# A change to a kernel

A Trainium2 kernel in raw Bass. Each change is traced through the code before it is run; then its result is given, and at the end why.

## The inputs

From the reference program:

~~~python
D_MODEL = 1024
BATCH = 1
SEQ = 128
DEPTH = 1
DEC_BATCH = 1
DEC_SEQ = 1024
PAST_LEN = 128
GRID_W = 64
H_A = 8
DK_A = 128
DV_A = 128
D_QK = H_A * DK_A
D_VA = H_A * DV_A
CHUNK = 64
CONV_K = 4
CONV_PAD_L = 2
D_B = 1024
NB_B = 8
BW_B = D_B // NB_B
LRU_C = 8.0
EPS = 1e-6
OFF_QKV = 2 * D_QK + D_VA
OFF_ZA = OFF_QKV + D_VA
OFF_XB = OFF_ZA + D_B
OFF_ZB = OFF_XB + D_B
IN_COLS = OFF_ZB + 4 * H_A
kernel_name = 'hybrid_gdn_rglru_prefix_diffusion_step'
~~~

The reference program's inputs, by name, type and shape:

~~~text
x_prompt: float32 [1, 128, 1024]
x_sample: float32 [1, 1024, 1024]
state_a_fwd: float32 [1, 1, 8, 128, 128]
state_a_bwd: float32 [1, 1, 8, 128, 128]
state_b_fwd: float32 [1, 1, 1024]
state_b_bwd: float32 [1, 1, 1024]
c: float32 [1, 1024]
c_ctx: float32 [1024]
norm_w: float32 [1, 1024]
w_mod: float32 [1, 1024, 3072]
b_mod: float32 [1, 3072]
w_in: float32 [1, 1024, 6176]
conv_a_w: float32 [1, 4, 3072]
conv_a_b: float32 [1, 3072]
a_log_fwd: float32 [1, 8]
dt_bias_fwd: float32 [1, 8]
a_log_bwd: float32 [1, 8]
dt_bias_bwd: float32 [1, 8]
onorm_a_w: float32 [1, 128]
conv_b_w: float32 [1, 4, 1024]
conv_b_b: float32 [1, 1024]
lru_wa_fwd: float32 [1, 8, 128, 128]
lru_ba_fwd: float32 [1, 1024]
lru_wx_fwd: float32 [1, 8, 128, 128]
lru_bx_fwd: float32 [1, 1024]
lru_lambda_fwd: float32 [1, 1024]
lru_wa_bwd: float32 [1, 8, 128, 128]
lru_ba_bwd: float32 [1, 1024]
lru_wx_bwd: float32 [1, 8, 128, 128]
lru_bx_bwd: float32 [1, 1024]
lru_lambda_bwd: float32 [1, 1024]
w_proj_a: float32 [1, 1024, 1024]
w_proj_b: float32 [1, 1024, 1024]
w_gate: float32 [1, 1024, 2048]
b_gate: float32 [1, 2048]
w_out: float32 [1, 1024, 1024]
final_norm_w: float32 [1024]
~~~

## The kernel

This version passes the check below. Parts that the changes do not touch are left out, as marked.

~~~python
from contextlib import ExitStack
import concourse.bass as bass
import numpy as np
from concourse import mybir
F32 = mybir.dt.float32
F32R = mybir.dt.float32r
ALU = mybir.AluOpType
ACT = mybir.ActivationFunctionType
AX = mybir.AxisListType
P = 128
D = 1024
KT = D // P
H = 8
CTX, LAT = 128, 1024
TOK = CTX + LAT
NT = TOK // P
TG = 3
NG = NT // TG
GW = TG * P
DIRS = 2
NI = NT * DIRS
# ... lines 22 to 24 left out
TAPS, PAD_L = 4, 2
GAP = TAPS - 1
RAW = PAD_L + CTX + GAP + LAT + 1
CONV = RAW - GAP
LAT0 = CTX + GAP
EPS = 1e-6
LRU_C = 8.0
PA_CONV = 0
PA_NORM = 120
PB = 128
PB_LRU = PB
PB_GATE = PB + 88
# ... lines 37 to 40 left out
GR_NEGCUM, GR_EXPCUM = range(2)
HT = H * NT
# ... lines 43 to 49 left out
NM = M_ONE + 1
class Resident:
    def __init__(self, nc, ctx):
        sb = lambda name, shape, dt=F32: ctx.enter_context(nc.sbuf_tensor(name, shape, dt))
        self.ident = sb("ident", [P, P + 1])
        self.par = sb("par", [P, 3 * P])
        with nc.sbuf_tensor("xt", [P, KT, TOK], F32) as self.xt:
            pass
        self.hhi = sb("h_hi", [P, KT, TOK], F32R)
        self.hlo = sb("h_lo", [P, KT, TOK], F32R)
        self.gates = None
        self.rate = sb("lru_rate", [P, 2, DIRS, H])
# ... lines 62 to 64 left out
class Shared:
    def __init__(self, nc, ctx):
        sb = lambda name, shape, dt=F32: ctx.enter_context(nc.sbuf_tensor(name, shape, dt))
        self.wst = sb("w", [P, 2, KT, P])
        self.whi = sb("w_hi", [P, 2, KT, P], F32R)
        self.wlo = sb("w_lo", [P, 2, KT, P], F32R)
        with nc.sbuf_tensor("o_w_hi4", [P, D], F32R) as self.hi4, nc.sbuf_tensor("o_w_lo4", [P, D], F32R) as self.lo4:
# ... lines 72 to 82 left out
    return ap.rearrange("p (j c) -> p j c", c=P)
def split_product(pe, out, hi, lo, rhi, rlo, k, last, stop=True):
# ... lines 85 to 93 stand in the diff
        return act.activation(rows[:, 1, g * GW:(g + 1) * GW], src[:, 0:GW], ACT.Copy)
    if g == 0:
        act.activation(rows[:, 0, PAD_L:PAD_L + CTX], src[:, 0:CTX], ACT.Copy)
# ... lines 97 to 103 left out
def front_stage(nc, R, A, oa, rows, decay_rows, gate_rows, W):
    with ExitStack() as ctx:
# ... lines 106 to 110 left out
        B = 32
        Q = P // B
        BB = B * B
        wst, whi, wlo, dt = W.wst[:, 0], W.whi, W.wlo, W.dt
        R.gates = sb("gates", [P, 5, DIRS, H, NT])
        k2 = sb("d_k", [P, 2, CONV])
        q2 = sb("d_q", [P, CONV])
# ... lines 118 to 123 stand in the diff
        w1 = sb("d_w1", [P, NI, P])
        w2 = sb("d_w2", [P, NI, P])
        kq = sb("d_kq", [P, NI, P])
        with nc.sbuf_tensor("wg_hi", [P, KT, 4 * H], F32R) as wghi, nc.sbuf_tensor("wg_lo", [P, KT, 4 * H], F32R) as wglo:
            pass
        qg = sb("d_qg", [P, DIRS, NT, P])
# ... lines 130 to 141 stand in the diff
        gam = qgf[:, 1184:1328].rearrange("p (d h t) -> p d h t", d=DIRS, h=H)
# ... lines 143 to 152 stand in the diff
        craw = sb("c_cols", [P, 2, KT])
        gain = sb("gain", [P, 2, KT])
        shift = sb("shift", [P, 2, KT])
        ss, ms, rstd = (sb(n, [P, NT]) for n in ("ss", "ms", "rstd"))
        dtb, alog, ea = (sb(n, [P, DIRS, H]) for n in ("dt_bias", "a_log", "exp_a_log"))
        lu, lw, ll, lr = (sb(n, [P, DIRS * H]) for n in ("lam_u", "lam_w", "lam_l", "lam_r"))
# ... lines 159 to 174 left out
        bank = [ctx.enter_context(nc.psum_tensor(f"db{i}", [P, 512], F32)) for i in range(8)]
# ... lines 176 to 180 left out
        row_of = lambda h, c: row[2 if h == H - 1 and c == 3 else (h + (2, 0, 1, 2)[c]) % 3]
        spans = lambda g: ((PAD_L, 0, CTX), (PAD_L + LAT0, CTX, GW)) if g == 0 else ((PAD_L + GAP + g * GW, 0, GW),)
# ... lines 183 to 186 left out
        S = {n: sem("d_" + n) for n in (
            "w_in", "w_hi", "w_lo",  "proj_mm", "proj_out", "clear", "taps", "tap0", "silu", "sq_q", "ssq_mm", "ssq",
            "kt", "ssk", "kn", "ssk4", "nc", "root", "kk", "u", "bf", "bb", "bin", "uz", "x_set", "sol", "t1", "t2",
# ... lines 190 to 197 stand in the diff
        ctx.callback(nc.all_engine_barrier)
        ctx.callback(lambda: nc.clear_and_free_semaphores(sems))
# ... lines 200 to 204 left out
        sources = [
# ... lines 206 to 215 left out
        ]
        small = [(dtb[:, 0, :], bcast("dt_bias_fwd")), (dtb[:, 1, :], bcast("dt_bias_bwd")),
# ... lines 218 to 224 stand in the diff
        PRE, PERW = 3, 4
        X1 = PRE + PERW * (H - 1) + 3
# ... lines 227 to 232 left out
        def low_done(eng, j):
            h, c = divmod(j - PRE, PERW)
            if j == X1:
                eng.wait_ge(S["w_lo"], PRE + 2 * H + 1)
            elif j < PRE or c < 2 or j == 0:
# ... lines 238 to 243 stand in the diff
            return bank[4 + d if level == 1 else (2 + 2 * d + p if level == 2 else 2 * d + p)]
        def mt_bank(n):
            return bank[(0, 1, 3)[n % NG]]
        @block.sync
        def _(sp):
            def load(j):
                if j:
                    low_done(sp, j - 1)
                sp.dma_start(wst[:, :, :], w_in[:, :, column_of[j]:column_of[j] + P]).then_inc(S["w_in"], 16)
            def decay_in(h):
                for d in range(DIRS):
                    src = decay_rows[GR_NEGCUM * DIRS + d, h * NT:(h + 1) * NT, :].rearrange("t p -> (t p)").unsqueeze(0)
                    sp.dma_start(dt[:, d * NT:(d + 1) * NT, :].rearrange("p t c -> p (t c)"),
                                 src.broadcast_to([P, NT * P])).then_inc(S["gr_in"], 16)
            def state_in(h):
                if h:
                    sp.wait_ge(S["ov"], h * STEPS * DIRS)
                for d, name in enumerate(("state_a_fwd", "state_a_bwd")):
                    sp.dma_start(state[:, d, :], A[name][0, 0, h]).then_inc(S["st_in"], 16)
# ... lines 263 to 265 left out
            def x_load(t):
                src = A["x_prompt"][0] if t == 0 else A["x_sample"][0, (t - 1) * P:t * P, :]
# ... lines 268 to 303 stand in the diff
            sp.wait_ge(S["dec_out"], 16)
            decay_in(0)
            def gate_rows_in(ks):
# ... lines 307 to 317 left out
            for h in range(H):
# ... lines 319 to 342 left out
                for d in range(DIRS):
                    src = decay_rows[GR_EXPCUM * DIRS + d, h * NT + 1:(h + 1) * NT, :].rearrange("t p -> (t p)")
# ... lines 345 to 366 left out
        def _(pool):
# ... lines 368 to 371 left out
            for t in range(NT):
                pool.wait_ge(S["x_sq"], t + 1)
                pool.tensor_scalar(ms[:, t:t + 1], ss[:, t:t + 1], 1.0 / D, EPS, ALU.mult, ALU.add).then_inc(S["x_ms"], 1)
                pool.wait_ge(S["x_ms"], t + 1)
                pool.tensor_tensor(rstd[:, t:t + 1], ms[:, t:t + 1], half[:, 0, t:t + 1], ALU.pow
                                   ).then_inc(S["x_rstd"], 1)
            for padded in row:
                pool.memset(padded[:, 0:PAD_L], 0.0)
                pool.memset(padded[:, PAD_L + CTX:PAD_L + CTX + GAP], 0.0)
# ... lines 381 to 388 stand in the diff
                    pool.wait_ge(S["gr_in"], (h + 1) * DIRS * 16)
                    pool.affine_select(out=dt[:, ds_, :], in_=dt[:, ds_, :], compare_op=ALU.is_ge, fill=1e30, base=0,
# ... lines 391 to 401 left out
            def clear_tail(h):
                pool.memset(temp[:, 0:BB].rearrange("p (b n) -> p b n", n=B)[:, :, NI:B], 0.0).then_inc(S["tz"], 1)
# ... lines 404 to 406 left out
            pool.wait_ge(S["x_t"], NT)
# ... lines 408 to 414 stand in the diff
            for h in range(H):
# ... lines 416 to 453 left out
        @block.scalar
# ... lines 455 to 468 stand in the diff
                act.wait_ge(S["proj_mm"], gi + 1)
                evacuate_lru(act, rows, bank[6 + gi % 2], q).then_inc(S["proj_out"], 1)
# ... lines 471 to 497 left out
            def first_tap(h, s):
                dst, c, src = (k2[:, h % 2, :], v2[:, :], q2[:, :])[s], QKV[s], row_of(h - 1, s)
                par = lambda a: R.par[:, PA_CONV + (a * 3 + c) * H + h:PA_CONV + (a * 3 + c) * H + h + 1]
# ... lines 501 to 509 left out
            def silu(h, s):
                act.wait_ge(S["taps"], order(h, s) + 1)
                dst = (k2[:, h % 2, :], v2[:, :], q2[:, :])[s]
                act.activation(dst, dst, ACT.Silu).then_inc(S["silu"], 1)
# ... lines 514 to 521 left out
            def branch_sums(h):
                act.wait_ge(S["ov"], (h + 1) * STEPS * DIRS)
                act.wait_ge(S["o0"], h + 1)
                for t in range(NT):
                    src = kacc[:, 0, :] if t == 0 else bank[(t - 1) // 4][:, (t - 1) % 4 * P:((t - 1) % 4 + 1) * P]
                    act.activation(cb_[:, t * P:(t + 1) * P], src, ACT.Square, accum_out=sso[:, t:t + 1]
                                   ).then_inc(S["osq"], 1)
            def branch_scale(h):
                act.wait_ge(S["ro"], h + 1)
                for t in range(NT):
                    src = kacc[:, 0, :] if t == 0 else bank[(t - 1) // 4][:, (t - 1) % 4 * P:((t - 1) % 4 + 1) * P]
# ... lines 533 to 541 left out
            def normalise(t):
                act.wait_ge(S["x_rstd"], t + 1)
                if t >= 2:
                    act.wait_ge(S["x_t"], t - 1)
                act.activation(xn[t % 2], x[t % NX], ACT.Copy, scale=rstd[:, t:t + 1]).then_inc(S["x_n"], 1)
            for t in range(NT):
                act.wait_ge(S[f"x{t % NX}"], 16 * (t // NX + 1))
                if t:
                    act.wait_ge(S["x_sq"], t)
# ... lines 551 to 575 stand in the diff
            act.wait_ge(S["gates_raw"], 2)
            act.activation(lu[:, :], lr[:, :], ACT.Exp, scale=-1.0).then_inc(S["act_exp"], 1)
            act.wait_ge(S["dve_w"], 2)
            act.activation(gl, gw, ACT.Ln).then_inc(S["act_ln"], 1)
            act.activation(ll[:, :], lw[:, :], ACT.Ln).then_inc(S["act_ln"], 1)
# ... lines 581 to 588 stand in the diff
            act.activation(flat(G_EXPCUM), bank[2][:, 0:NI * H], ACT.Exp).then_inc(S["cum_exp"], 1)
            act.wait_ge(S["cum_mm"], 2)
# ... lines 591 to 601 stand in the diff
            for n in range(NI):
# ... lines 603 to 655 left out
                def first_blocks(ns):
                    for b in range(2):
                        bs = slice(b * B, (b + 1) * B)
                        act.activation(w2[bs, ns, bs], amat[bs, :].rearrange("p (b n) -> p n b", n=B)[:, ns, :], ACT.Copy
                                       ).then_inc(S["w2c"], 1)
# ... lines 661 to 735 left out
        def _(pe):
            ident = R.ident[:, 0:P]
            ones = R.ident[:, P:P + 1]
            def project(j, g, ks=range(KT)):
                gi = j * NG + g
# ... lines 741 to 751 stand in the diff
            def turned(out, src, g):
                for t in range(TG * g, TG * (g + 1)):
                    mm = pe.transpose(out[:, t % TG * P:(t % TG + 1) * P], src(t), ident)
# ... lines 755 to 758 left out
                turned(out, lambda t: kacc[:, t, :], g).then_inc(S["ot"], 1)
# ... lines 760 to 775 stand in the diff
                        mm = pe.transpose(bank[4][:, j * P:(j + 1) * P], rows_in_[:, j, :], ident)
                    mm.then_inc(S["rows_t"], 1)
                if t:
                    pe.wait_ge(S["x_e"], t)
                pe.wait_ge(S["x_n"], t + 1)
                for k in range(KT):
# ... lines 782 to 823 stand in the diff
            tri_at = lambda m: tri[:, m * P:(m + 1) * P]
            sums = ((tri_at(M_TRIU), tri_at(M_TRIL)), (tri_at(M_STRIL), tri_at(M_STRIU)), (ones_, ones_))
            for n, pair in enumerate(sums):
                for d in range(DIRS):
# ... lines 828 to 843 stand in the diff
                key = lambda t: k2[:, h % 2, tile_at(t):tile_at(t) + P]
                query = lambda t: q2[:, tile_at(t):tile_at(t) + P]
                value = lambda t: v2[:, tile_at(t):tile_at(t) + P]
# ... lines 847 to 1004 left out
        def _(dve):
            n_own = [0]
            def link(ins):
                n_own[0] += 1
                ins.then_inc(S["own"], 1)
                dve.wait_ge(S["own"], n_own[0])
# ... lines 1011 to 1027 left out
            def lru_tap(a):
                par = lambda at: R.par[:, PB_LRU + at * H:PB_LRU + at * H + 1]
                if a == 0:
                    dve.wait_ge(S["proj_out"], (block_of(H - 1, 0) + 1) * NG)
                    dve.wait_ge(S["kqt"], H * NG * DIRS)
                    ins = dve.tensor_scalar(W.xc, rows[:, 0, 0:CONV], par(0), par(4), ALU.mult, ALU.add)
                else:
                    dve.wait_ge(S["tap_x"], a)
                    ins = dve.scalar_tensor_tensor(out=W.xc, in0=rows[:, 0, a:a + CONV], scalar=par(a), in1=W.xc,
# ... lines 1037 to 1049 left out
            def low(j):
                dve.wait_ge(S["w_hi"], j + 1)
                dve.tensor_tensor(wlo[:, j % 2], wst[:, :, :], whi[:, j % 2].bitcast(F32),
                                  ALU.subtract).then_inc(S["w_lod"], 1)
# ... lines 1054 to 1057 left out
            link(dve.scalar_tensor_tensor(out=sct[:, :], in0=sct[:, :], scalar=1.0,
                                          in1=craw[:, :, :].rearrange("p a k -> p (a k)"), op0=ALU.add, op1=ALU.mult))
# ... lines 1060 to 1067 stand in the diff
                    dve.tensor_scalar(R.par[:, PB + 40:PB + 72], R.par[:, PB + 40:PB + 72], 0.5, None, ALU.mult)
                    dve.tensor_scalar(R.par[:, B_SCALE:B_SCALE + KT], R.par[:, B_SCALE:B_SCALE + KT], 1.0, None, ALU.add)
                    link(dve.tensor_scalar(R.par[:, PB_GATE:PB_GATE + 16], R.par[:, PB_GATE:PB_GATE + 16], 0.5, None,
                                           ALU.mult))
                dve.wait_ge(S["x_t"], t + 1)
                for half_ in range(2):
# ... lines 1074 to 1092 stand in the diff
                dve.wait_ge(S["h_hi"], k + 1)
                dve.tensor_tensor(R.hlo[:, k, :], hf[:, k % 2, :], R.hhi[:, k, :].bitcast(F32), ALU.subtract
                                  ).then_inc(S["h_lo"], 1)
            for k in range(KT):
                if k >= 2:
                    dve.wait_ge(S["h_lo"], k - 1)
                for a, ts in ((0, slice(0, CTX)), (1, slice(CTX, TOK))):
# ... lines 1100 to 1109 stand in the diff
            for d in range(DIRS):
                ins = dve.tensor_tensor(gx[:, :, d, :], graw[:, :, 2 * d * H:(2 * d + 1) * H],
                                        dtb[:, d, :].unsqueeze(1).broadcast_to([P, NT, H]), ALU.add)
            link(ins)
            gxf = gx.rearrange("p t d h -> p (t d h)")
            lam = R.par[:, PB + 72:PB + 88]
# ... lines 1116 to 1120 left out
            dve.tensor_scalar(gw, gu, 1.0, None, ALU.add).then_inc(S["dve_w"], 1)
            dve.tensor_scalar(lw[:, :], lu[:, :], 1.0, None, ALU.add).then_inc(S["dve_w"], 1)
            link(dve.tensor_scalar(ea[:, :, :], ea[:, :, :], -1.0, None, ALU.mult))
            dve.wait_ge(S["dve_w"], 2)
            def softplus(out, u, w, r, ln, xx, sign):
                link(dve.reciprocal(r, w))
                link(dve.tensor_scalar(out, w, -1.0, None, ALU.add))
                link(dve.tensor_tensor(out, u, out, ALU.subtract))
                link(dve.tensor_tensor(out, out, r, ALU.mult))
                dve.wait_ge(S["act_ln"], 2)
                link(dve.tensor_tensor(out, out, ln, ALU.add))
                link(dve.tensor_scalar(r, xx, sign, 0.0, ALU.mult, ALU.max))
                link(dve.tensor_tensor(out, out, r, ALU.add))
            softplus(gt, gu, gw, gr, gl, gxf, 1.0)
            sp_ = gt.rearrange("p (t d h) -> p t d h", t=NT, d=DIRS)
            for d in range(DIRS):
                ins = dve.tensor_tensor(gam[:, d], sp_[:, :, d, :].rearrange("p t h -> p h t"),
                                        ea[:, d, :].unsqueeze(2).broadcast_to([P, H, NT]), ALU.mult)
            ins.then_inc(S["gates_raw"], 1)
            dve.wait_ge(S["act_th"], DIRS)
# ... lines 1141 to 1152 stand in the diff
                dve.wait_ge(S["ssq_mm"], h + 1)
                dve.tensor_scalar(ssq[:, h % 2, :], bank[5][:, 0:NT], P * EPS, P * EPS * EPS, ALU.mult,
                                  ALU.add).then_inc(S["ssq"], 1)
                dve.wait_ge(S["ssk"], (h + 1) * NT)
                dve.tensor_scalar(ssk4[:, :], ssk[:, :], EPS, None, ALU.add).then_inc(S["ssk4"], 1)
# ... lines 1158 to 1166 left out
                for g in range(NG):
                    dve.wait_ge(S["kk"], h * NG + g + 1)
                    for d in range(DIRS):
                        if g == 0:
                            dve.wait_ge(S["dexp"], h * NI + (d + 1) * NT)
                        for t in range(TG * g, TG * (g + 1)):
                            ins = dve.scalar_tensor_tensor(out=umat[:, d * NT + t, :],
# ... lines 1174 to 1176 left out
                        ins.then_inc(S["u"], 1)
                    if h and g == 1:
                        norms(h - 1)
# ... lines 1180 to 1185 stand in the diff
                    dve.wait_ge(S["w1d"], h * 2)
                for b in range(Q):
# ... lines 1188 to 1198 left out
                def solve(k):
                    n, m = B - 1 - k, k + 1
                    prod = tmp[:, 0:n * m].rearrange("p (i c) -> p i c", c=m)
                    low_rows = xmat[:, (k + 1) * B:BB].rearrange("p (i c) -> p i c", c=B)[:, :, 0:m]
# ... lines 1203 to 1278 left out
def tail_stage(nc, R, A, oa, ob, gb, gate_rows, rows, W):
    with ExitStack() as ctx:
# ... lines 1281 to 1286 left out
        wst, whi, wlo, xc, gw = W.wst, W.whi, W.wlo, W.xc, W.gw
        with nc.sbuf_tensor("l_tg", [P, 4, CONV], F32) as tg:
# ... lines 1289 to 1315 left out
        bank = [ctx.enter_context(nc.psum_tensor(f"mb{i}", [P, 512], F32)) for i in range(8)]
# ... lines 1317 to 1323 left out
        HALF = D // 2
# ... lines 1325 to 1328 left out
        S = {n: sem("t_" + n) for n in (
            "w_hi", "w_lo", "mm", "x1_mm", "xc_hi", "xc_lo", "gw_hi", "gw_lo", "gate_mm", "gate_t", "taps", "own", "z_t", "z2", "a", "th", "a2",
            "m", "root", "p", "b", "scan", "states", "out", "store", "nb_t", "nb", "nb_out", "xz_out", "gate", "gb_out0", "gb_out1", "gb_in",
             "o_in0", "o_in1", "o_in2", "o_hi", "o_lo", "tile", "fold", "mix", "mix_hi", "mix_lo",
            "gate_in", "half", "x_in0", "x_in1", "o_mm", "scaled", "y", "ss", "ms", "rs", "fin", "store0", "store1", "g_half")}
# ... lines 1334 to 1383 left out
        par = lambda at, i: R.par[:, PB_LRU + at * H + i:PB_LRU + at * H + i + 1]
# ... lines 1385 to 1397 left out
            def load(j):
                if j >= 2:
                    sp.wait_ge(S["w_lo"], j - 1)
                sp.dma_start(wst[:, slot(j), :, :], source(stream[j])).then_inc(S[f"w_in{j % 2}"], 16)
# ... lines 1402 to 1511 left out
            def high(item):
                j = place[item]
                act.wait_ge(S[f"w_in{j % 2}"], 16 * (j // 2 + 1))
                if item == 1:
                    act.wait_ge(S["x1_mm"], 1)
                elif 2 <= item < NB:
                    act.wait_ge(S["mm"], (item - 1) * NG)
                elif item == NB:
                    act.wait_ge(S["store"], 16 * H)
                    act.wait_ge(S["gb_out0"], 16 * KT // 2)
                    act.wait_ge(S["gb_out1"], 16 * KT // 2)
                elif item >= NB + KT - 2:
                    act.wait_ge(S["mm"], (item - KT + 1) * NG)
                act.activation(whi_of(item), wst[:, slot(j)], ACT.Copy).then_inc(S["w_hi"], 1)
            def evac(p, g):
                kind, i = blocks[p]
                act.wait_ge(S["mm"], p * NG + g + 1)
                if kind == "x":
                    if g == 0:
                        act.wait_ge(S["taps"], i - 1)
                    evacuate_lru(act, rows, bank_of(p, g), g).then_inc(S["xz_out"], 1)
                elif kind == "z":
                    if g == 0:
                        act.wait_ge(S["z2"], i)
                    evacuate_lru(act, rows, bank_of(p, g), NG + g).then_inc(S["xz_out"], 1)
                elif kind == "g":
                    br, m = i % 2, i // 2
                    if br and g == 0 and m >= 2:
                        act.wait_ge(S[f"gb_out{m % 2}"], 16 * (m // 2))
                    dst = gst[:, m % 2, tok(g)] if br else mixed[:, m, tok(g)]
                    at = PB_GATE + br * KT + m
                    act.activation(dst, bank_of(p, g)[:, 0:GW], ACT.Tanh, scale=0.5,
                                   bias=R.par[:, at:at + 1]).then_inc(S["gate"], 1)
# ... lines 1545 to 1652 left out
            def project(p):
                pe.wait_ge(S["w_lo"], place[p] + 1)
                groups = [(g, (k,)) for k in range(KT) for g in range(NG)] if p in by_channel else [
                    (g, range(KT)) for g in range(NG)]
                for g, ks in groups:
                    if ks[0] == 0:
                        free(bank_of(p, g))
                    if g == 0 and p in (FIRST_A, FIRST_B):
                        pe.wait_ge(S["o_lo"], (p == FIRST_B) * KT + ks[0] + 1)
                    for k in ks:
                        mm = product(p, g, k)
                    if ks[-1] == KT - 1:
                        mm.then_inc(S["mm"], 1)
                        used[bank_of(p, g).name] = (out_sem(p), out_count(p, g))
                    elif p in (FIRST_A - 1, FIRST_B - 1, NB - 1) and g == NG - 1:
                        mm.then_inc(S["tile"], 1)
# ... lines 1669 to 1716 left out
            def link(ins):
                n_own[0] += 1
                ins.then_inc(S["own"], 1)
                dve.wait_ge(S["own"], n_own[0])
# ... lines 1721 to 1846 left out
def build(nc, A):
# ... lines 1848 to 1850 left out
    decay_rows = nc.dram_tensor("decay_rows", (2 * DIRS, HT, P), F32, kind="Internal").ap()
    gate_rows = nc.dram_tensor("gate_rows", (2, D), F32, kind="Internal").ap()
    with ExitStack() as ctx:
        R = Resident(nc, ctx)
        rows = ctx.enter_context(nc.sbuf_tensor("padded_rows", [P, 2, RAW], F32))
        W = Shared(nc, ctx)
# ... lines 1857 to 1865 left out
def kernel(**inputs):
# ... lines 1867 to 1870 left out
    for name in _INS:
        a = np.ascontiguousarray(inputs[name])
        arrays[f"in_{name}"] = a
        args[name] = nc.dram_tensor(f"in_{name}", a.shape, mybir.dt.from_np(a.dtype), kind="ExternalInput").ap()
    arrays["in_consts"] = constants()
    args["consts"] = nc.dram_tensor("in_consts", (P, NM * P), F32, kind="ExternalInput").ap()
    for name, shape in _OUTS:
        args[name] = nc.dram_tensor(f"out_{name}", shape, F32, kind="ExternalOutput").ap()
# ... lines 1879 to 1881 left out
~~~

## The check

Each version is built for the chip and then run in the instruction-level simulator with its race detector on. The run must end, and the outputs must be finite and agree with the reference within bounds. A version can fail by a data race, a semaphore race, a deadlock, NaN or inf, wrong values, a read of memory that it has not written, or a refusal by the build. The simulator fills memory that was never written with NaN and refuses most reads of bytes that still belong to an earlier tile. The race detector takes semaphore waits and drains, with what follows from them, as order. Queue order serves between TensorE's matmuls and transposes, except in the row-tile case below; on another engine it does not order a compute instruction's write after an earlier compute instruction's read, whatever the distance. It also counts as data races, when nothing orders them, two engines on one PSUM bank and 32-partition quadrant, reads included; two matmuls from different row tiles of one tiling mode into one bank and quadrant; and two Pool instructions in which different Q7 cores both read or both write the same 16 partitions, the cores being counted from each operand's start partition. A wait on an engine's compute instruction covers its earlier compute instructions. Most reads of SBUF or PSUM bytes last written under another tensor's name are refused, padding included.

## Change 1, to the kernel above

~~~diff
--- before.py
+++ after.py
@@ -85,9 +85,6 @@
     pe.matmul(out, hi, rhi, start=(k == 0), stop=False)
     pe.matmul(out, hi, rlo, start=False, stop=False)
     return pe.matmul(out, lo, rhi, start=False, stop=(last and stop))
-def keep_busy(pe, out, ident, n):
-    for _ in range(n):
-        pe.matmul(out, ident, ident, start=True, stop=True)
 def evacuate_lru(act, rows, src, q):
     g = q % NG
     if q >= NG:
@@ -118,6 +115,9 @@
         v2 = sb("d_v", [P, CONV])
         row2 = sb("d_row2", [P, RAW])
         cb_ = sb("d_cb", [P, CONV])
+        with nc.sbuf_tensor("v_w_hi", [P, KT, P], F32R) as vhi, nc.sbuf_tensor("v_w_pad", [P, P], F32), \
+                nc.sbuf_tensor("v_w_lo", [P, KT, P], F32R) as vlo:
+            pass
         kn = sb("d_kn", [P, NT, P])
         vt = sb("d_vt", [P, NT, P])
         umat = sb("d_u", [P, NI, P])
@@ -130,12 +130,12 @@
         flat_of = lambda v: v[:, :, :].rearrange("p t c -> p (t c)")
         hf = flat_of(umat).rearrange("p (a c) -> p a c", a=2)
         xsq = hf[:, 0, 0:D]
-        x = (flat_of(w1)[:, 0:D], flat_of(w1)[:, D:2 * D], flat_of(w2)[:, 0:D])
-        xn = (flat_of(w2)[:, D:2 * D], flat_of(dt)[:, 0:D])
+        x = (flat_of(w1)[:, 0:D], flat_of(w1)[:, D:2 * D], flat_of(w2)[:, 0:D], flat_of(w2)[:, D:2 * D])
+        xn = (flat_of(dt)[:, 0:D], flat_of(dt)[:, D:2 * D])
         wg = flat_of(w1)[:, 2 * D:2 * D + 256].rearrange("p (k n) -> p k n", k=KT)
         kqf = flat_of(kq)
-        tri, ones_, gfeat, dec_rows = (kqf[:, 0:512], kqf[:, 512:640], kqf[0:4 * H, 640:640 + TOK],
-                                       kqf[0:HT, 640 + TOK:NI * P].rearrange("p (a c) -> p a c", a=4))
+        tri, ones_, modrow, dec_rows = (kqf[:, 0:512], kqf[:, 512:640], kqf[0:2, 640:640 + 512],
+                                        kqf[0:HT, 640 + TOK:NI * P].rearrange("p (a c) -> p a c", a=4))
         qgf = qg[:, :, :, :].rearrange("p d t c -> p (d t c)")
         rows_in_ = qgf[:, 512:896].rearrange("p (a c) -> p a c", a=3)
         graw = qgf[:, 896:1184].rearrange("p (t n) -> p t n", t=NT)
@@ -143,10 +143,10 @@
         gx = qgf[:, 1328:1472].rearrange("p (t d h) -> p t d h", t=NT, d=DIRS)
         gu, gw, gl, gr, gt = (qgf[:, 1472 + 144 * i:1616 + 144 * i] for i in range(5))
         temp = W.wst[:, 1].rearrange("p k n -> p (k n)")
-        wmod = (flat_of(kn)[:, 0:D], flat_of(vt)[:, 0:D], temp[:, 0:D], cb_[:, 0:D])
+        wmod = tuple(v[:, 0:D].rearrange("p (k a n) -> p k a n", k=2, a=2) for v in (
+            flat_of(kn), flat_of(vt), temp, cb_, q2, v2, k2[:, 0, :], k2[:, 1, :]))
         wlast = (k2[:, 0, 0:D], v2[:, 0:D], cb_[:, 0:D])
         NL = len(wlast)
-        modrow = k2[0:2, :, :].rearrange("p a c -> p (a c)")
         crow = v2[0:2 * KT, 0:P]
         sc = sb("silu_c", [P, 2, KT])
         sct = sb("silu_c_tanh", [P, 2 * KT])
@@ -190,8 +190,8 @@
             "w1d", "w1p", "w2c", "w2p", "w_lod", "tz", "vt_mm", "vt", "kq_mm", "kqt", "mt", "mt_out", "it", "it_out", "eg_in",
             "qg", "gr_in", "dsel", "dexp", "st_in", "p1", "vnu", "p2", "vk", "vn", "p3", "st", "st0", "ov",
             "consts_in", "rows_in", "small_in", "rows_zero", "c_in", "c_t", "c_done", "sil_c_t", "silu_c", "ident_in", "wm0", "wm1",
-            "wm2", "wm3", "x0", "x1", "x2", "rows_t", "par_done", "mod_k", "mod_row", "mod_t", "mod", "x_sq", "x_ms", "x_rstd", "x_n", "x_t",
-            "x_e", "wg_hi", "wg_lo", "h_f", "h_hi", "h_lo", "g_mm", "g_row", "g_t", "g_copy", "act_exp", "dve_w", "act_ln",
+            "wm2", "wm3", "wm4", "wm5", "wm6", "wm7", "x0", "x1", "x2", "x3", "rows_t", "par_done", "mod_part", "mod_row", "mod_t", "mod", "x_sq", "x_ms", "x_rstd", "x_n", "x_t",
+            "x_e", "wg_hi", "wg_lo", "h_f", "h_hi", "h_lo", "g_mm", "g_copy", "act_exp", "dve_w", "act_ln",
             "act_th", "gates_raw", "beta", "cum_mm", "cum_exp", "dec_t", "dec_copy", "dec_out", "gl_in0", "gl_in1", "gl_in2", "gl_mm",
             "gl_copy", "gl_bias", "gl_row", "gl_out", "o0", "osq", "osum", "ro", "kacc", "z2", "ot", "fin", "own", "tap_x", "xtaps")}
         S["oa_store"], S["st_store"] = W.sems["oa_store"], W.sems["st_store"]
@@ -218,7 +218,7 @@
                  (alog[:, 0, :], bcast("a_log_fwd")), (alog[:, 1, :], bcast("a_log_bwd")),
                  (wg, A["w_in"][0, :, 6 * D:6 * D + 4 * H].rearrange("(k p) n -> p k n", p=P))]
         consts = [(tri, A["consts"][:, 0:M_ID * P]), (ones_, A["consts"][:, M_ONE * P:NM * P])]
-        NW, NX = 4, 3
+        NX, NC, PARTS = 4, KT // 2, 4
         B_SHIFT, B_SCALE = PC + 32, PC + 40
         order = lambda h, s: 3 * h + ((0, 2, 1)[s] if h == 0 else s)
         QKV = (1, 2, 0)
@@ -238,6 +238,8 @@
                 eng.wait_ge(S["w_lo"], j + 1 if j < PRE else PRE + 2 * h + c + 1)
             else:
                 eng.wait_ge(S["w_lod"], 2 * h + c - 1)
+        def proj_bank(gi):
+            return bank[2 + gi if gi < 2 * NG else 1 if gi == 2 * NG else 6 + gi % 2]
         def step_tile(s, d):
             return s if (s == 0 or d == 0) else NT - s
         def back_bank(level, d, p):
@@ -268,36 +270,47 @@
                 if t >= NX:
                     sp.wait_ge(S["x_n"], t - NX + 1)
                 sp.dma_start(x[t % NX], src).then_inc(S[f"x{t % NX}"], 16)
-            def mod_load(n):
-                if n >= NW:
-                    sp.wait_ge(S["mod_k"], n - NW + 1)
-                sp.dma_start(wmod[n % NW], A["w_mod"][0, n // 2 * P:(n // 2 + 1) * P, n % 2 * D:(n % 2 + 1) * D]
-                             ).then_inc(S[f"wm{n % NW}"], 16)
+            def mod_load(c, q):
+                if c >= 2:
+                    sp.wait_ge(S["mod_part"], (c - 2) * PARTS + q + 1)
+                n = c % 2 * PARTS + q
+                src = A["w_mod"][0, 2 * q * P:2 * (q + 1) * P, 0:2 * D].rearrange(
+                    "(k p) (a c n) -> c p k a n", p=P, a=2, c=NC)[c]
+                for k in range(2):
+                    sp.dma_start(wmod[n][:, k], src[:, k]).then_inc(S[f"wm{n}"], 16)
             for a, src in enumerate((A["c_ctx"], A["c"][0])):
                 sp.dma_start(crow[a * KT:(a + 1) * KT, :], src.rearrange("(k p) -> k p", p=P)).then_inc(S["c_in"], 16)
-            x_load(0)
-            x_load(1)
+            for t in range(NX):
+                x_load(t)
             sp.wait_ge(S["rows_zero"], 1)
-            for t in range(NT):
-                if t < KT:
-                    mod_load(2 * t)
-                    mod_load(2 * t + 1)
-                if t + 2 < NT:
-                    x_load(t + 2)
-                if t in (1, 2):
-                    for c, r, src, n in sources[(t - 1) * 9:t * 9]:
-                        sp.dma_start(rows_in_[r:r + n, c, :], src).then_inc(S["rows_in"], 16)
-                elif t == 3:
-                    for dst, src in small:
-                        sp.dma_start(dst, src).then_inc(S["small_in"], 16)
-                elif t == 4:
-                    load(0)
-                elif t == 5:
-                    for dst, src in consts:
-                        sp.dma_start(dst, src).then_inc(S["consts_in"], 16)
-                elif t == 7:
-                    load(1)
+            for c, r, src, n in sources[0:9]:
+                sp.dma_start(rows_in_[r:r + n, c, :], src).then_inc(S["rows_in"], 16)
+            mod_load(0, 0)
+            x_load(4)
+            mod_load(0, 1)
+            for c, r, src, n in sources[9:18]:
+                sp.dma_start(rows_in_[r:r + n, c, :], src).then_inc(S["rows_in"], 16)
+            x_load(5)
+            mod_load(0, 2)
+            for dst, src in small:
+                sp.dma_start(dst, src).then_inc(S["small_in"], 16)
+            x_load(6)
+            mod_load(0, 3)
+            load(0)
+            x_load(7)
+            mod_load(1, 0)
+            x_load(8)
+            mod_load(1, 1)
+            mod_load(1, 2)
+            mod_load(1, 3)
+            load(1)
+            for dst, src in consts:
+                sp.dma_start(dst, src).then_inc(S["consts_in"], 16)
+            for q in range(PARTS):
+                mod_load(2, q)
             load(2)
+            for q in range(PARTS):
+                mod_load(3, q)
             load(3)
             sp.wait_ge(S["dec_copy"], 1)
             sp.dma_start(decay_rows.rearrange("a r p -> r a p"), dec_rows).then_inc(S["dec_out"], 16)
@@ -381,8 +394,8 @@
                 pool.memset(padded[:, RAW - 1:RAW], 0.0).then_inc(S["clear"], 1)
             def low(j):
                 pool.wait_ge(S["w_hi"], j + 1)
-                pool.tensor_tensor(wlo[:, j % 2], wst[:, :, :], whi[:, j % 2].bitcast(F32),
-                                   ALU.subtract).then_inc(S["w_lo"], 1)
+                hi, lo = (vhi[:, :, :], vlo[:, :, :]) if j == 2 else (whi[:, j % 2], wlo[:, j % 2])
+                pool.tensor_tensor(lo, wst[:, :, :], hi.bitcast(F32), ALU.subtract).then_inc(S["w_lo"], 1)
             def select_decays(h):
                 for d in range(DIRS):
                     ds_ = slice(d * NT, (d + 1) * NT)
@@ -408,7 +421,7 @@
             pool.wait_ge(S["wg_lo"], 1)
             pool.memset(w1[:, :, :], 0.0).then_inc(S["clear"], 1)
             pool.memset(w2[:, :, :], 0.0).then_inc(S["clear"], 1)
-            pool.wait_ge(S["mod_k"], 2 * KT)
+            pool.wait_ge(S["mod_part"], PARTS * (NC - 1))
             clear_tail(0)
             low(3)
             select_decays(0)
@@ -455,14 +468,16 @@
         def _(act):
             def high(j):
                 act.wait_ge(S["w_in"], 16 * j + 16)
-                if j >= 2:
+                if j == 2:
+                    act.wait_ge(S["mod_part"], PARTS * (NC - 1))
+                elif j > 2:
                     act.wait_ge(S["proj_mm"], (j - 1) * NG)
-                act.activation(whi[:, j % 2], wst[:, :, :], ACT.Copy).then_inc(S["w_hi"], 1)
+                act.activation(vhi[:, :, :] if j == 2 else whi[:, j % 2], wst[:, :, :], ACT.Copy).then_inc(S["w_hi"], 1)
             def evac(j, g, dst):
                 gi = j * NG + g
                 act.wait_ge(S["proj_mm"], gi + 1)
                 for at, lo, hi in spans(g):
-                    ins = act.activation(dst[:, at:at + hi - lo], bank[6 + gi % 2][:, lo:hi], ACT.Copy)
+                    ins = act.activation(dst[:, at:at + hi - lo], proj_bank(gi)[:, lo:hi], ACT.Copy)
                 ins.then_inc(S["proj_out"], 1)
             def evac_lru(j, g, q):
                 gi = j * NG + g
@@ -551,25 +566,23 @@
                 act.activation(xsq, x[t % NX], ACT.Square, accum_out=ss[:, t:t + 1]).then_inc(S["x_sq"], 1)
                 if t:
                     normalise(t - 1)
+                if t == 7:
+                    high(0)
             normalise(NT - 1)
             act.wait_ge(S["small_in"], 16 * len(small))
             act.activation(wghi[:, :, :], wg, ACT.Copy).then_inc(S["wg_hi"], 1)
-            high(0)
-            high(1)
             act.wait_ge(S["x_sq"], NT)
             for k in range(KT):
+                if k == 1:
+                    high(1)
+                elif k == 7:
+                    high(2)
                 act.wait_ge(S["h_f"], k + 1)
                 act.activation(R.hhi[:, k, :], hf[:, k % 2, :], ACT.Copy).then_inc(S["h_hi"], 1)
-            for g in range(NG):
-                act.wait_ge(S["g_mm"], 1)
-                act.activation(gfeat[:, g * GW:(g + 1) * GW], bank[5 + g][0:4 * H, 0:GW], ACT.Copy).then_inc(S["g_row"], 1)
             act.wait_ge(S["clear"], 5)
-            for g in range(NG):
-                act.wait_ge(S["proj_mm"], g + 1)
-                for at, lo, hi in spans(g):
-                    ins = act.activation(row_of(-1, 0)[:, at:at + hi - lo], bank[2 + g][:, lo:hi], ACT.Copy)
-                ins.then_inc(S["proj_out"], 1)
-            high(2)
+            for j, s in ((0, 0), (1, 2)):
+                for g in range(NG):
+                    evac(j, g, row_of(-1, s))
             act.wait_ge(S["gates_raw"], 1)
             act.activation(gu, gt, ACT.Exp, scale=-1.0).then_inc(S["act_exp"], 1)
             act.activation(ea[:, :, :], alog[:, :, :], ACT.Exp).then_inc(S["act_exp"], 1)
@@ -581,8 +594,6 @@
             for d in range(DIRS):
                 act.activation(R.gates[:, G_BETA, d].rearrange("p h t -> p t h"),
                                graw[:, :, (2 * d + 1) * H:(2 * d + 2) * H], ACT.Tanh, scale=0.5).then_inc(S["act_th"], 1)
-            evac(1, 0, row_of(-1, 2))
-            evac(1, 1, row_of(-1, 2))
             flat = lambda kind: R.gates[:, kind].rearrange("p d h t -> p (d h t)")
             act.wait_ge(S["cum_mm"], 1)
             act.activation(flat(G_NEGCUM), bank[2][:, 0:NI * H], ACT.Copy, scale=-1.0).then_inc(S["cum_exp"], 1)
@@ -591,11 +602,11 @@
             act.activation(flat(G_EXPREST), bank[3][:, 0:NI * H], ACT.Exp).then_inc(S["cum_exp"], 1)
             act.wait_ge(S["cum_mm"], 3)
             act.activation(flat(G_EXPALL), bank[4][:, 0:NI * H], ACT.Exp).then_inc(S["cum_exp"], 1)
-            evac(1, 2, row_of(-1, 2))
+            evac(2, 0, row_of(-1, 1))
+            silu(0, 0)
+            evac(2, 1, row_of(-1, 1))
             high(3)
-            silu(0, 0)
-            for g in range(NG):
-                evac(2, g, row_of(-1, 1))
+            evac(2, 2, row_of(-1, 1))
             silu(0, 2)
             square_q(0)
             act.wait_ge(S["cum_exp"], 4)
@@ -741,11 +752,12 @@
                 if ks[0] == 0:
                     if g == 0:
                         low_done(pe, j)
-                    if gi >= 2:
+                    if gi > 2 * NG:
                         pe.wait_ge(S["proj_out"], gi - 1)
                 ts = slice(g * GW, (g + 1) * GW)
+                hi, lo = (vhi, vlo) if j == 2 else (whi[:, j % 2], wlo[:, j % 2])
                 for k in ks:
-                    mm = split_product(pe, bank[6 + gi % 2][:, 0:GW], whi[:, j % 2, k, :], wlo[:, j % 2, k, :],
+                    mm = split_product(pe, proj_bank(gi)[:, 0:GW], hi[:, k, :], lo[:, k, :],
                                        R.hhi[:, k, ts], R.hlo[:, k, ts], k, k == KT - 1)
                 if ks[-1] == KT - 1:
                     mm.then_inc(S["proj_mm"], 1)
@@ -760,16 +772,25 @@
             pe.wait_ge(S["ident_in"], 16)
             pe.wait_ge(S["c_in"], 32)
             pe.transpose(bank[4][:, 0:2 * KT], crow, R.ident[0:2 * KT, 0:2 * KT]).then_inc(S["c_t"], 1)
-            keep_busy(pe, bank[7][:, 0:P], ident, 9)
             pe.wait_ge(S["silu_c"], 1)
+            def modulation(c, q):
+                n = c % 2 * PARTS + q
+                pe.wait_ge(S[f"wm{n}"], 32 * (c // 2 + 1))
+                if q == 0 and c >= 2:
+                    pe.wait_ge(S["mod"], 3 * c)
+                for k in range(2):
+                    mm = pe.matmul(bank[0 if c == 1 else 1][0:2, :], sc[:, :, 2 * q + k],
+                                   wmod[n][:, k].rearrange("p a n -> p (a n)"), start=(q == 0 and k == 0),
+                                   stop=(q == PARTS - 1 and k == 1))
+                mm.then_inc(S["mod_part"], 1)
+            def mod_turned(c):
+                pe.wait_ge(S["mod_row"], c + 1)
+                pe.wait_ge(S["mod"], 3 * c)
+                for i in range(4):
+                    mm = pe.transpose(bank[1][:, 2 * i:2 * i + 2], modrow[:, i * P:(i + 1) * P], R.ident[0:2, 0:2])
+                mm.then_inc(S["mod_t"], 1)
             for t in range(NT):
-                for n in range(2 * t, 2 * t + 2) if t < KT else ():
-                    pe.wait_ge(S[f"wm{n % NW}"], 16 * (n // NW + 1))
-                    for m in range(2):
-                        mm = pe.matmul(bank[n % 2 * 2 + m][0:2, :], sc[:, :, t], wmod[n % NW][:, m * 512:(m + 1) * 512],
-                                       start=(t == 0), stop=(t == KT - 1))
-                    mm.then_inc(S["mod_k"], 1)
-                if t == 6:
+                if t == 5:
                     pe.wait_ge(S["rows_in"], 16 * len(sources))
                     pe.wait_ge(S["c_done"], 1)
                     for j in range(3):
@@ -782,42 +803,51 @@
                     mm = pe.transpose(bank[6 + k // 4][:, (k % 4) * P:(k % 4 + 1) * P], xn[t % 2][:, k * P:(k + 1) * P],
                                       ident)
                 mm.then_inc(S["x_t"], 1)
-            for i in range(2 * KT):
-                if i % 4 == 0:
-                    pe.wait_ge(S["mod_row"], i // 4 + 1)
-                mm = pe.transpose(bank[5][:, 2 * i:2 * i + 2], modrow[:, i * P:(i + 1) * P], R.ident[0:2, 0:2])
-            mm.then_inc(S["mod_t"], 1)
-            keep_busy(pe, bank[0][:, 0:P], ident, 23)
+                if 3 <= t < 7:
+                    modulation(0, t - 3)
+                elif t == 7:
+                    mod_turned(0)
+            for q in range(PARTS):
+                modulation(1, q)
             pe.wait_ge(S["x_e"], NT)
-            pe.wait_ge(S["mod"], 2)
             pe.wait_ge(S["par_done"], 1)
-            low_done(pe, 0)
             pe.wait_ge(S["wg_lo"], 1)
+            pe.wait_ge(S["mod_row"], 2)
+            def first_blocks(k):
+                pe.wait_ge(S["h_hi"], k + 1)
+                for j in range(2):
+                    low_done(pe, j)
+                    for g in range(NG):
+                        ts = slice(g * GW, (g + 1) * GW)
+                        b = proj_bank(j * NG + g)
+                        pe.matmul(b[:, 0:GW], whi[:, j, k, :], R.hhi[:, k, ts], start=(k == 0), stop=False)
+                        pe.matmul(b[:, 0:GW], wlo[:, j, k, :], R.hhi[:, k, ts], start=False, stop=False)
+                pe.wait_ge(S["h_lo"], k + 1)
+                for j in range(2):
+                    for g in range(NG):
+                        ts = slice(g * GW, (g + 1) * GW)
+                        mm = pe.matmul(proj_bank(j * NG + g)[:, 0:GW], whi[:, j, k, :], R.hlo[:, k, ts], start=False,
+                                       stop=(k == KT - 1))
+                        if k == KT - 1:
+                            mm.then_inc(S["proj_mm"], 1)
+                for t in range(NT):
+                    ts = slice(t * P, (t + 1) * P)
+                    at = bank[0][:, t * 4 * H:(t + 1) * 4 * H]
+                    pe.matmul(at, R.hhi[:, k, ts], wghi[:, k, :], start=(k == 0 and t == 0), stop=False,
+                              skip_group_check=True)
+                    pe.matmul(at, R.hhi[:, k, ts], wglo[:, k, :], start=False, stop=False, skip_group_check=True)
+                    mm = pe.matmul(at, R.hlo[:, k, ts], wghi[:, k, :], start=False, stop=(k == KT - 1),
+                                   skip_group_check=True)
+                return mm
             for k in range(KT):
-                pe.wait_ge(S["h_hi"], k + 1)
-                for g in range(NG):
-                    ts = slice(g * GW, (g + 1) * GW)
-                    pe.matmul(bank[2 + g][:, 0:GW], whi[:, 0, k, :], R.hhi[:, k, ts], start=(k == 0), stop=False)
-                    pe.matmul(bank[2 + g][:, 0:GW], wlo[:, 0, k, :], R.hhi[:, k, ts], start=False, stop=False)
-                pe.wait_ge(S["h_lo"], k + 1)
-                for g in range(NG):
-                    ts = slice(g * GW, (g + 1) * GW)
-                    mm = pe.matmul(bank[2 + g][:, 0:GW], whi[:, 0, k, :], R.hlo[:, k, ts], start=False, stop=(k == KT - 1))
-                    if k == KT - 1:
-                        mm.then_inc(S["proj_mm"], 1)
-                for g in range(NG):
-                    ts = slice(g * GW, (g + 1) * GW)
-                    mm = split_product(pe, bank[5 + g][0:4 * H, 0:GW], wghi[:, k, :], wglo[:, k, :], R.hhi[:, k, ts],
-                                       R.hlo[:, k, ts], k, k == KT - 1)
+                mm = first_blocks(k)
+                if k % 2 == 0 and k < KT - 2:
+                    mod_turned(k // 2 + 1)
+                elif k in (1, 3):
+                    for q in range(PARTS):
+                        modulation(k // 2 + 2, q)
             mm.then_inc(S["g_mm"], 1)
-            pe.wait_ge(S["g_row"], NG)
-            project(1, 0)
-            for t in range(NT):
-                mm = pe.transpose(bank[0][:, t * 4 * H:(t + 1) * 4 * H], gfeat[:, t * P:(t + 1) * P],
-                                  R.ident[0:4 * H, 0:4 * H])
-            mm.then_inc(S["g_t"], 1)
-            project(1, 1)
-            project(1, 2)
+            project(2, 0)
             pe.wait_ge(S["consts_in"], 16 * len(consts))
             pe.wait_ge(S["gates_raw"], 3)
             pe.wait_ge(S["proj_out"], NG)
@@ -828,16 +858,15 @@
                     mm = pe.matmul(bank[2 + n][:, d * HT:(d + 1) * HT], pair[d],
                                    gam[:, d].rearrange("p h t -> p (h t)"), start=True, stop=True)
                 mm.then_inc(S["cum_mm"], 1)
-            project(2, 0)
+            project(2, 1)
             pe.wait_ge(S["cum_exp"], 2)
             for a, kind in enumerate((G_NEGCUM, G_EXPCUM)):
                 for d in range(DIRS):
-                    mm = pe.transpose(bank[1][0:HT, (2 * a + d) * P:(2 * a + d + 1) * P],
+                    mm = pe.transpose(bank[5][0:HT, (2 * a + d) * P:(2 * a + d + 1) * P],
                                       R.gates[:, kind, d].rearrange("p h t -> p (h t)"), ident)
             mm.then_inc(S["dec_t"], 1)
-            project(2, 1)
             project(2, 2)
-            keep_busy(pe, bank[5][:, 0:P], ident, 10)
+            pe.wait_ge(S["dec_copy"], 1)
             pe.wait_ge(S["cum_exp"], 4)
             for h in range(H):
                 last = h == H - 1
@@ -1060,8 +1089,25 @@
             dve.tensor_scalar(sc[:, :, :], sct[:, :].rearrange("p (a k) -> p a k", a=2), 0.5, None,
                               ALU.mult).then_inc(S["silu_c"], 1)
             xt = R.xt
+            def mod_rows(c):
+                dve.wait_ge(S["mod_part"], PARTS * (c + 1))
+                if c:
+                    dve.wait_ge(S["mod_t"], c)
+                dve.tensor_copy(modrow, bank[0 if c == 1 else 1][0:2, :]).then_inc(S["mod_row"], 1)
+            def gains(c):
+                dve.wait_ge(S["mod_t"], c + 1)
+                ks = slice(2 * c, 2 * c + 2)
+                per_k = lambda v: v[:, :, ks].rearrange("p a k -> p k a")
+                par_k = lambda at: R.par[:, at + 2 * c:at + 2 * c + 2].unsqueeze(2).broadcast_to([P, 2, 2])
+                mod_of = lambda i: bank[1][:, 4 * i:4 * i + 4].rearrange("p (k a) -> p k a", a=2)
+                dve.tensor_tensor(per_k(gain), mod_of(1), par_k(B_SCALE), ALU.add).then_inc(S["mod"], 1)
+                dve.tensor_tensor(per_k(shift), mod_of(0), par_k(B_SHIFT), ALU.add).then_inc(S["mod"], 1)
+                dve.wait_ge(S["mod"], 3 * c + 2)
+                dve.tensor_tensor(per_k(gain), per_k(gain), par_k(PA_NORM), ALU.mult).then_inc(S["mod"], 1)
+                dve.wait_ge(S["mod"], 3 * c + 3)
             for t in range(NT):
                 if t == 7:
+                    mod_rows(0)
                     dve.wait_ge(S["rows_t"], 1)
                     dve.tensor_copy(R.par[:, :], bank[4][:, 0:3 * P]).then_inc(S["par_done"], 1)
                     dve.wait_ge(S["par_done"], 1)
@@ -1074,19 +1120,9 @@
                     ins = dve.tensor_copy(xt[:, 4 * half_:4 * half_ + 4, t * P:(t + 1) * P], v3(bank[6 + half_][:, :]))
                 ins.then_inc(S["x_e"], 1)
                 if t == 7:
-                    dve.wait_ge(S["mod_k"], 2 * KT)
-                    for i in range(4):
-                        dve.tensor_copy(modrow[:, i * 512:(i + 1) * 512], bank[i][0:2, :]).then_inc(S["mod_row"], 1)
+                    gains(0)
             dve.wait_ge(S["wg_hi"], 1)
             dve.tensor_tensor(wglo[:, :, :], wg, wghi[:, :, :].bitcast(F32), ALU.subtract).then_inc(S["wg_lo"], 1)
-            dve.wait_ge(S["mod_t"], 1)
-            per_k = lambda v: v.rearrange("p a k -> p k a")
-            par_k = lambda at: R.par[:, at:at + KT].unsqueeze(2).broadcast_to([P, KT, 2])
-            mod_of = lambda i: bank[5][:, 2 * KT * i:2 * KT * (i + 1)].rearrange("p (k a) -> p k a", a=2)
-            dve.tensor_tensor(per_k(gain[:, :, :]), mod_of(1), par_k(B_SCALE), ALU.add).then_inc(S["mod"], 1)
-            dve.tensor_tensor(per_k(shift[:, :, :]), mod_of(0), par_k(B_SHIFT), ALU.add).then_inc(S["mod"], 1)
-            dve.wait_ge(S["mod"], 2)
-            link(dve.tensor_tensor(per_k(gain[:, :, :]), per_k(gain[:, :, :]), par_k(PA_NORM), ALU.mult))
             dve.wait_ge(S["x_e"], NT)
             dve.wait_ge(S["x_sq"], NT)
             def low_rows(k):
@@ -1100,10 +1136,16 @@
                     ins = dve.tensor_scalar(hf[:, k % 2, ts], xt[:, k, ts], gain[:, a, k:k + 1], shift[:, a, k:k + 1],
                                             ALU.mult, ALU.add)
                 ins.then_inc(S["h_f"], 1)
-                if k:
+                if k % 2:
+                    if k == 1:
+                        mod_rows(1)
                     low_rows(k - 1)
-            low_rows(KT - 1)
-            dve.wait_ge(S["g_t"], 1)
+                    low_rows(k)
+                    if k < KT - 1:
+                        if k > 1:
+                            mod_rows(k // 2 + 1)
+                        gains(k // 2 + 1)
+            dve.wait_ge(S["g_mm"], 1)
             dve.tensor_copy(graw.rearrange("p t n -> p (t n)"), bank[0][:, 0:NT * 4 * H]).then_inc(S["g_copy"], 1)
             dve.wait_ge(S["g_copy"], 1)
             dve.wait_ge(S["small_in"], 16 * len(small))
@@ -1141,12 +1183,8 @@
             dve.tensor_scalar(R.gates[:, G_BETA], R.gates[:, G_BETA], 1.0, 0.5, ALU.add, ALU.mult).then_inc(S["beta"], 1)
             conv(0, 0, range(TAPS))
             dve.wait_ge(S["dec_t"], 1)
-            dve.tensor_copy(dec_rows.rearrange("r a p -> r (a p)"), bank[1][0:HT, :]).then_inc(S["dec_copy"], 1)
+            dve.tensor_copy(dec_rows.rearrange("r a p -> r (a p)"), bank[5][0:HT, :]).then_inc(S["dec_copy"], 1)
             conv(0, 2, range(TAPS))
-            softplus(sct[:, :], lu[:, :], lw[:, :], lr[:, :], ll[:, :], lam, -1.0)
-            rate = R.rate[:, :, :, :].rearrange("p s d h -> p s (d h)")
-            dve.tensor_scalar(rate[:, 0], sct[:, :], LRU_C / 2, None, ALU.mult)
-            dve.tensor_scalar(rate[:, 1], sct[:, :], -LRU_C / 2, None, ALU.mult)
             conv(0, 1, range(TAPS))
             for h in range(H):
                 last = h == H - 1
@@ -1180,6 +1218,11 @@
                 for d in range(DIRS):
                     ins = dve.tensor_tensor(nrest[:, d, :], ncol[:, d, :], R.gates[:, G_EXPREST, d, h, :], ALU.mult)
                 link(ins)
+                if h == 0:
+                    softplus(sct[:, :], lu[:, :], lw[:, :], lr[:, :], ll[:, :], lam, -1.0)
+                    rate = R.rate[:, :, :, :].rearrange("p s d h -> p s (d h)")
+                    dve.tensor_scalar(rate[:, 0], sct[:, :], LRU_C / 2, None, ALU.mult)
+                    dve.tensor_scalar(rate[:, 1], sct[:, :], -LRU_C / 2, None, ALU.mult)
                 dve.wait_ge(S["u"], (h + 1) * 2 * NG)
                 if h:
                     dve.wait_ge(S["w1p"], h * 2)
~~~

### Trace

1. The hunks in order.
 - `keep_busy` and its calls go.
 - `vhi`, a pad and `vlo` are opened and closed just before `kn`, `vt`.
 - `x` gains a slot in `w2`; `xn` moves to `dt`; `modrow` moves to `kqf[0:2, 640:1152]`, replacing `gfeat`.
 - `wmod` becomes eight buffers.
 - Semaphores `wm4`–`wm7`, `x3`, `mod_part` come; `mod_k`, `g_row`, `g_t` go.
 - `proj_bank` maps gi 0–5 to banks 2–7, 6 to bank 1, then 6/7.
 - The sync queue is reordered.
 - `high`/`low` use `vhi`/`vlo` for j=2.
 - Modulation runs in four column chunks through banks 0 and 1.
 - Gates accumulate token-major in bank 0; blocks 0 and 1 share `first_blocks`.
 - The decay transposes move to bank 5; the lambda softplus moves into h=0.

2. Shapes. `src` for chunk c, part q is `[p, k=2, a=2, n=256]`; each `src[:, k]` is [128,2,256], as is `wmod[n][:, k]` (1024 columns as 2·2·256). The matmul moves 512 columns against `sc[:, :, 2*q + k]`, giving [2,512], one bank. `modrow` pieces 0,1 are shift and 2,3 scale for k=2c, 2c+1; `mod_of(1)` reads columns 4–7, scale. This agrees with `gain`.

3. Do the eight buffers overwrite live data? `crow` lies in `v2`, which is `wmod[5]`, and `mod_load(1, 1)` has no wait of its own. Before it the queue runs `x_load(8)`, which waits `x_n` ≥ 5. `normalise(4)` waits `x_t` ≥ 3, and those transposes follow the `c_t` transpose on TensorE. The read of `crow` is covered. For c=2, q: `mod_part` ≥ q+1; for c=3: ≥ 4+q+1; both name the exact previous reader. Sum per semaphore: two DMAs of 16, waits of 32 then 64, the full counts the Trainium skill's DMA page demands.

4. `vhi` takes 4096 B, the pad 512 B, `vlo` 4096 B; `kn` is 4608 B. So `vhi` lies on `kn` and `vlo` on `vt`, which are `wmod[0]`, `wmod[1]`, last used by chunk 2. `high(2)` waits `mod_part` ≥ PARTS*(NC-1) = 12, modulation(2) complete. Pool's `low` follows through `w_hi`. Both are written under their own names before `project(2, ·)`. The later writes of `kn` and `vt` are in omitted lines; the key and value transposes stand after `project(2, 2)` on TensorE. `temp`, which is `wmod[2]`, is cleared after the same 12.

5. Token loading: `x_load(t)` for t ≥ 4 waits `x_n` ≥ t-3, and ACT squares before normalising. `xn` in `dt` reaches column 2047 of 2304; `decay_in(0)` comes after `dec_out`. The `w2` memset waits `x_t` ≥ 9.

6. Does chunk 0 interlock? TensorE runs modulation(0,0..3) at t=3..6. DVE at t=7 waits `mod_part` ≥ 4, copies bank 1 and signals `mod_row` 1. TensorE at t=7 transposes into bank 1 columns 0–7; `gains(0)` waits `mod_t` 1. DVE signals `x_e` 8 before `gains(0)`, so t=8 is not held up. The bank 4 parameter rows come at t=5, after `c_done`; `first_blocks` waits `par_done` before reusing bank 4.

7. Middle trips. TensorE waits `mod_row` ≥ 2 before bank 0 receives gate products, so the DVE read of chunk 1 in bank 0 is finished. DVE does that copy at k=1, needing only `mod_part` 8, done earlier. TensorE k=0 needs `h_lo` 1, which follows the copy. ACT's `high(1)` sits before its k=1 `h_f` wait; `load(1)` needs `w_lo` 1 only. After k=0, `mod_turned(1)` waits `mod_row` 2 and `mod` 3. DVE `gains(1)` brings `mod` to 6. After k=1, modulation(2) waits `mod` 6, then writes bank 1. At DVE k=3 `mod_rows(2)` waits `mod_part` 12; `low_rows(2)` precedes `gains(2)`, so `first_blocks(2)` can finish and reach `mod_turned(2)`. The k=3/4/5 trip repeats with 9, 16 and 12. No cycle.

8. Is each gain ready? k=0,1 use chunk 0; k=2 follows `gains(1)` at k=1; k=4 follows k=3; k=6 follows k=5. `gains` ends with `mod` ≥ 3c+3, covering the shift too.

9. Bank 0 accumulation has one `start`, at k=0, t=0. The output has 128 partitions, so by the Trainium skill's PSUM page that clears the bits of the bank in all four quadrants. Other t's first write overwrites its own 32 columns; later ones add. 9·32 = 288 columns. Interleaving is in one bank but disjoint columns, so no sum is lost. The result is already token by gate, `graw`'s layout. DVE waits `g_mm`, set on the last product of k=7.

10. Bank 1 for gi=6 has no `proj_out` wait: could DVE still be reading `gains(3)`? `low_done(pe, 2)` needs `w_lo` 3, hence `high(2)`, which ACT issues at k=7 after waiting `h_f` 7. DVE signals that at k=6, after `gains(3)` at k=5. Ordered.

11. Remaining banks. Cumulative sums in 2–4 wait `proj_out` 3, the three evacuations of block 0. gi=7 (bank 7) waits 6; gi=8 (bank 6) waits 7; gi=9 waits 8, gi=7's evacuation. Decay transposes use bank 5 after `project(2, 1)` has waited 6, which includes gi=3. DVE's read of bank 5 is fenced by the new `dec_copy` wait. ACT's `evac(2, 0)` comes after `cum_exp` 4; TensorE's `project(2, 2)` waits for that evacuation (`proj_out` 7), which needs only `cum_mm` 3 and `proj_mm` 7, both given earlier on TensorE, so there is no cycle. `silu(0, 0)` needs only `conv(0, 0)`, which does not wait for `dec_t`.

12. j=3: `high(3)` writes `whi[:, 1]` after `proj_mm` 6, both first blocks done. `load(3)` waits `w_lo` 3. `k2[:, 0, :]`, `q2`, `v2` are rewritten by DVE convolutions after DVE itself waited `mod_part` 16.

13. The moved softplus uses its own small tiles and `link`s; `R.rate` is consumed in the tail, after the barrier. The lines placing `low(0..2)` and any further `keep_busy` use are omitted; nothing printed contradicts the new scheme.

14. The riskiest access is `project(2, 0)` writing bank 1 without a direct wait; the `h_f` ≥ 7 wait ahead of `high(2)` closes it through `w_lo`. `vhi` over `kn` is closed by `mod_part` ≥ 12. No fault emerged; a pass is expected.

Verdict before the run: it passes the check (chance of passing: 83 in 100).

### Result

The version passed the check.

## Why change 1 passed

A near version failed with a data race:

~~~text
PsumBankConflict: PSUM bank conflict (core 0): PE WRITE(db1) and the earlier DVE READ(db1) both use PSUM bank 1, partitions 0-31, and nothing orders them: the earlier instruction is DVE instruction #26 and engine PE is only synchronized with DVE instructions through #24.
Prior Instruction I-8691 : DVE TensorTensor out=[dt.float32@shift_set:[[16, 128], [1, 2], [8, 2]]] in=[dt.float32@db1_set:[[512, 128], [1, 4]], dt.float32@par_set+288:[[384, 128], [1, 2], [0, 2]]] op=AluOpType.add  update:S[d_mod]++1
[cut]
~~~

From that version to this one:

~~~diff
--- before.py
+++ after.py
@@ -780,5 +780,5 @@
                     pe.wait_ge(S["mod"], 3 * c)
                 for k in range(2):
-                    mm = pe.matmul(bank[c == 1 and 0 or 1][0:2, :], sc[:, :, 2 * q + k],
+                    mm = pe.matmul(bank[0 if c == 1 else 1][0:2, :], sc[:, :, 2 * q + k],
                                    wmod[n][:, k].rearrange("p a n -> p (a n)"), start=(q == 0 and k == 0),
                                    stop=(q == PARTS - 1 and k == 1))
@@ -1094,5 +1094,5 @@
                 if c:
                     dve.wait_ge(S["mod_t"], c)
-                dve.tensor_copy(modrow, bank[c == 1 and 0 or 1][0:2, :]).then_inc(S["mod_row"], 1)
+                dve.tensor_copy(modrow, bank[0 if c == 1 else 1][0:2, :]).then_inc(S["mod_row"], 1)
             def gains(c):
                 dve.wait_ge(S["mod_t"], c + 1)
~~~

The easiest place to break was PSUM bank 1 between chunk 0 and chunk 1. After `mod_turned(0)` puts the transposes in bank 1, DVE's `gains(0)` reads them through `mod_of`. TensorE then calls `modulation(1, q)` right after its token loop. The only guard against `gains` there is `if q == 0 and c >= 2`, so chunk 1 has none. Its safety comes from `bank[0 if c == 1 else 1]`, which sends chunk 1 to bank 0, and `mod_rows` reads it there.

The near version wrote `bank[c == 1 and 0 or 1]`. Since 0 is falsy in Python, that gives 1 for every c. Chunk 1 then entered bank 1 beside `gains(0)`. The message names the DVE add into `shift` (#26) reading `db1`, with PE synchronized only through #24. The PE write is not named; it is likely the first matmul of `modulation(1, 0)`.

The deciding rule, from the check's text, is that two engines on one bank and quadrant need an order; the Trainium skill's PSUM page says such overlap also errs on the chip (this kernel not run there). Chunks 2 and 3 return to bank 1 behind `mod` ≥ 6 and 9, each the full count of the preceding `gains`. Bank 0 passes to the gate sums only after `pe.wait_ge(S["mod_row"], 2)`.

The trace in hindsight. Step 7 came nearest: it puts chunk 1 in bank 0 and counts `mod` 6 and 9 for the later returns to bank 1. Neither it nor step 6 asked whether `modulation(1, q)`, which has no `mod` wait, could meet `gains(0)` in bank 1; step 14 ranked another bank 1 access as riskiest. The main risk was thus closed only by stating the bank.

Step 7 is false in "needing only `mod_part` 8": `mod_rows(1)` also waits `mod_t` ≥ 1, which `mod_turned(0)` had already supplied on TensorE before chunk 1.

Steps 4 and 13 rested on left-out lines, the later writes of `kn` and `vt` and the placing of `low(0..2)`; the pass settles both for the simulator.

To carry over. When a change rotates partial results through PSUM banks with a per-chunk index expression, evaluate that expression for every chunk, and for each chunk exempt from the reuse wait check that its bank differs from the one another engine may still be reading.
